# Accumulate flags of the idle-time filler matmuls that share the wide PSUM tile with real work

A Trainium2 kernel in Tile, reviewed for correctness before it was run.

## The reference

~~~python
import math
import jax, jax.numpy as jnp
from jax import lax
import numpy as np
D_MODEL = 1024
BATCH = 1
SEQ = 512
DEPTH = 2
DEC_BATCH = 1
DEC_SEQ = 64
PAST_LEN = 512
CHUNK = 64
C_CONV = D_MODEL // 2
CONV_WIDTH = 31
HEAD_DIM = 64
N_HEADS = (D_MODEL // 2) // HEAD_DIM
N_KV_HEADS = 2
GROUP = N_HEADS // N_KV_HEADS
ATTN_WIDTH = N_HEADS * HEAD_DIM
MIX_WIDTH = C_CONV + ATTN_WIDTH
N_IDX_HEADS = 8
IDX_DIM = 64
TOPK_MAX = 256
ROPE_THETA = 10000.0
QUERY_BLOCK = 128
D_FF = -(-8 * D_MODEL // (3 * 256)) * 256
IN_DIM = 2 * C_CONV + (N_HEADS + 2 * N_KV_HEADS) * HEAD_DIM + N_IDX_HEADS * IDX_DIM + IDX_DIM + N_IDX_HEADS
ALPHA = (2 * DEPTH) ** 0.25
BETA = (8 * DEPTH) ** -0.25
ATTN_SCALE = HEAD_DIM ** -0.5
IDX_SCALE = IDX_DIM ** -0.5
IDX_HEAD_SCALE = N_IDX_HEADS ** -0.5
LN_EPS = 1e-5
kernel_name = "hybrid_conv_dsa_stream_step"
def layer_norm(x, g, b):
    xf = x.astype(jnp.float32)
    mu = jnp.mean(xf, axis=-1, keepdims=True)
    var = jnp.mean(jnp.square(xf - mu), axis=-1, keepdims=True)
    y = (xf - mu) * lax.rsqrt(var + LN_EPS) * g.astype(jnp.float32) + b.astype(jnp.float32)
    return y.astype(x.dtype)
def rope(x, pos):
    half = x.shape[-1] // 2
    inv = ROPE_THETA ** (-jnp.arange(half, dtype=jnp.float32) / half)
    ang = pos.astype(jnp.float32)[:, None] * inv[None, :]
    cos = jnp.cos(ang)[None, :, None, :]
    sin = jnp.sin(ang)[None, :, None, :]
    xf = x.astype(jnp.float32)
    x1, x2 = xf[..., :half], xf[..., half:]
    return jnp.concatenate([x1 * cos - x2 * sin, x2 * cos + x1 * sin], axis=-1).astype(x.dtype)
def conv_mixer(u, conv_state, conv_w, conv_b, ln_g, ln_b):
    full = jnp.concatenate([conv_state.astype(u.dtype), u], axis=1)
    y = lax.conv_general_dilated(full, conv_w[:, None, :].astype(u.dtype), window_strides=(1,),
                                 padding='VALID', dimension_numbers=('NWC', 'WIO', 'NWC'),
                                 feature_group_count=C_CONV) + conv_b
    y = jax.nn.silu(layer_norm(y, ln_g, ln_b))
    return y, full[:, -(CONV_WIDTH - 1):]
def dsa_attention(q, k, v, qi, ki, wi, q_pos, topk):
    B, T = q.shape[0], q.shape[1]
    S = k.shape[1]
    qb = min(QUERY_BLOCK, T)
    nb = T // qb
    key_chunk = jnp.arange(S, dtype=jnp.int32) // CHUNK
    ki32 = ki.astype(jnp.float32)
    bidx = jnp.arange(B)[:, None, None]
    def block(args):
        q_b, qi_b, wi_b, pos_b = args
        q_chunk = pos_b // CHUNK
        admit = key_chunk[None, :] <= q_chunk[:, None]
        dots = jnp.einsum('bqhd,bsd->bqhs', qi_b.astype(jnp.float32), ki32) * IDX_SCALE
        score = jnp.einsum('bqh,bqhs->bqs', wi_b.astype(jnp.float32), jax.nn.relu(dots))
        score = jnp.where(admit[None], score, -jnp.inf)
        _, idx = lax.top_k(score, topk)
        valid = (idx // CHUNK) <= q_chunk[None, :, None]
        kg = k[bidx, idx].astype(jnp.float32)
        vg = v[bidx, idx].astype(jnp.float32)
        qg = q_b.reshape(B, qb, N_KV_HEADS, GROUP, HEAD_DIM).astype(jnp.float32)
        logits = jnp.einsum('bqgrd,bqkgd->bqgrk', qg, kg) * ATTN_SCALE
        logits = jnp.where(valid[:, :, None, None, :], logits, -jnp.inf)
        p = jax.nn.softmax(logits, axis=-1)
        o = jnp.einsum('bqgrk,bqkgd->bqgrd', p, vg)
        return o.reshape(B, qb, ATTN_WIDTH).astype(q.dtype)
    def split(a):
        return jnp.moveaxis(a.reshape((B, nb, qb) + a.shape[2:]), 1, 0)
    out = lax.map(block, (split(q), split(qi), split(wi), q_pos.reshape(nb, qb)))
    return jnp.moveaxis(out, 0, 1).reshape(B, T, ATTN_WIDTH)
def trunk_layer(x, conv_state, k_past, v_past, ki_past,
                w_in, conv_w, conv_b, cln_g, cln_b, w_o, ln1_g, ln1_b,
                w_gate_up, w_down, ln2_g, ln2_b):
    B, T, _ = x.shape
    past = k_past.shape[1]
    pos = jnp.arange(T, dtype=jnp.int32) + past
    sizes = (C_CONV, C_CONV, ATTN_WIDTH, N_KV_HEADS * HEAD_DIM, N_KV_HEADS * HEAD_DIM,
             N_IDX_HEADS * IDX_DIM, IDX_DIM, N_IDX_HEADS)
    points = [sum(sizes[:i + 1]) for i in range(len(sizes) - 1)]
    h = x @ w_in
    a, g, q, k, v, qi, ki, wi = jnp.split(h, points, axis=-1)
    u = a * jax.nn.sigmoid(g)
    conv_out, new_conv = conv_mixer(u, conv_state, conv_w, conv_b, cln_g, cln_b)
    q = rope(q.reshape(B, T, N_HEADS, HEAD_DIM), pos)
    k = rope(k.reshape(B, T, N_KV_HEADS, HEAD_DIM), pos)
    v = v.reshape(B, T, N_KV_HEADS, HEAD_DIM)
    qi = rope(qi.reshape(B, T, N_IDX_HEADS, IDX_DIM), pos)
    ki = rope(ki[:, :, None, :], pos)[:, :, 0]
    wi = wi * IDX_HEAD_SCALE
    k_all = jnp.concatenate([k_past.astype(k.dtype), k], axis=1)
    v_all = jnp.concatenate([v_past.astype(v.dtype), v], axis=1)
    ki_all = jnp.concatenate([ki_past.astype(ki.dtype), ki], axis=1)
    topk = min(TOPK_MAX, k_all.shape[1] // 4)
    attn_out = dsa_attention(q, k_all, v_all, qi, ki_all, wi, pos, topk)
    mix = jnp.concatenate([conv_out, attn_out], axis=-1) @ w_o
    x = layer_norm(ALPHA * x + mix, ln1_g, ln1_b)
    gate, up = jnp.split(x @ w_gate_up, 2, axis=-1)
    ffn = (jax.nn.silu(gate) * up) @ w_down
    x = layer_norm(ALPHA * x + ffn, ln2_g, ln2_b)
    return x, k, v, ki, new_conv
def setup_inputs(seed: int = 0) -> dict:
    key = jax.random.key(seed)
    ks = jax.random.split(key, 20)
    def nrm(k, shape, s):
        return jax.random.normal(k, shape, jnp.float32) * s
    return {
        "x_prompt": nrm(ks[0], (BATCH, SEQ, D_MODEL), 1.0),
        "x_sample": nrm(ks[1], (DEC_BATCH, DEC_SEQ, D_MODEL), 1.0),
        "cache_k": nrm(ks[2], (DEPTH, DEC_BATCH, PAST_LEN, N_KV_HEADS, HEAD_DIM), 1.0),
        "cache_v": nrm(ks[3], (DEPTH, DEC_BATCH, PAST_LEN, N_KV_HEADS, HEAD_DIM), 1.0),
        "cache_k_idx": nrm(ks[4], (DEPTH, DEC_BATCH, PAST_LEN, IDX_DIM), 1.0),
        "state_conv": nrm(ks[5], (DEPTH, DEC_BATCH, CONV_WIDTH - 1, C_CONV), 0.5),
        "w_in": nrm(ks[6], (DEPTH, D_MODEL, IN_DIM), D_MODEL ** -0.5),
        "conv_w": nrm(ks[7], (DEPTH, CONV_WIDTH, C_CONV), CONV_WIDTH ** -0.5),
        "conv_b": nrm(ks[8], (DEPTH, C_CONV), 0.02),
        "conv_ln_g": 1.0 + nrm(ks[9], (DEPTH, C_CONV), 0.02),
        "conv_ln_b": nrm(ks[10], (DEPTH, C_CONV), 0.02),
        "w_o": nrm(ks[11], (DEPTH, MIX_WIDTH, D_MODEL), MIX_WIDTH ** -0.5 * BETA),
        "ln1_g": 1.0 + nrm(ks[12], (DEPTH, D_MODEL), 0.02),
        "ln1_b": nrm(ks[13], (DEPTH, D_MODEL), 0.02),
        "w_gate_up": nrm(ks[14], (DEPTH, D_MODEL, 2 * D_FF), D_MODEL ** -0.5),
        "w_down": nrm(ks[15], (DEPTH, D_FF, D_MODEL), D_FF ** -0.5 * BETA),
        "ln2_g": 1.0 + nrm(ks[16], (DEPTH, D_MODEL), 0.02),
        "ln2_b": nrm(ks[17], (DEPTH, D_MODEL), 0.02),
    }
def reference(x_prompt, x_sample, cache_k, cache_v, cache_k_idx, state_conv,
              w_in, conv_w, conv_b, conv_ln_g, conv_ln_b, w_o, ln1_g, ln1_b,
              w_gate_up, w_down, ln2_g, ln2_b):
    Bp = x_prompt.shape[0]
    dt = x_prompt.dtype
    empty_kv = jnp.zeros((Bp, 0, N_KV_HEADS, HEAD_DIM), dt)
    empty_ki = jnp.zeros((Bp, 0, IDX_DIM), dt)
    zero_conv = jnp.zeros((Bp, CONV_WIDTH - 1, C_CONV), dt)
    hp, hs = x_prompt, x_sample
    kp, vp, kip, cp = [], [], [], []
    ksl, vsl, kisl, csl = [], [], [], []
    for l in range(DEPTH):
        w = (w_in[l], conv_w[l], conv_b[l], conv_ln_g[l], conv_ln_b[l], w_o[l],
             ln1_g[l], ln1_b[l], w_gate_up[l], w_down[l], ln2_g[l], ln2_b[l])
        hp, k1, v1, ki1, c1 = trunk_layer(hp, zero_conv, empty_kv, empty_kv, empty_ki, *w)
        hs, k2, v2, ki2, c2 = trunk_layer(hs, state_conv[l], cache_k[l], cache_v[l], cache_k_idx[l], *w)
        kp.append(k1); vp.append(v1); kip.append(ki1); cp.append(c1)
        ksl.append(k2); vsl.append(v2); kisl.append(ki2); csl.append(c2)
    return (hp, hs,
            jnp.stack(kp), jnp.stack(vp), jnp.stack(kip), jnp.stack(cp),
            jnp.stack(ksl), jnp.stack(vsl), jnp.stack(kisl), jnp.stack(csl))
_drawn_inputs = setup_inputs
def setup_inputs(seed=0):
    import zlib
    import numpy as np
    out = dict(_drawn_inputs(seed))
    spreads = {}
    factors = {'conv_b': 6.432, 'conv_ln_g': 8.0, 'conv_ln_b': 8.0, 'cache_k': 2.758}
    for name, (base, spread) in spreads.items():
        noise = np.random.default_rng([zlib.crc32(name.encode()), seed]).standard_normal(out[name].shape)
        drawn = base * np.exp(spread * noise) if base else spread * noise
        out[name] = __import__('jax').numpy.asarray(drawn.astype(out[name].dtype))
    for name, factor in factors.items():
        out[name] = (out[name] * factor).astype(out[name].dtype)
    return out
~~~

## The kernel before

This version passed the check below.

Parts that the change does not touch are left out, as marked.

~~~python
import heapq
import math
import re
import numpy as np
import concourse.bass as bass
import concourse.tile as tile
from concourse import mybir
from concourse._compat import with_exitstack
F32 = mybir.dt.float32
F32R = mybir.dt.float32r
AF = mybir.ActivationFunctionType
OP = mybir.AluOpType
PSUM = bass.MemoryType.PSUM
P = 128
D = 1024
KD = D // P
NP = 512
NS = 64
T = NP + NS
HT = T // 2
DEPTH = 2
PAST = 512
CC = 512
NCT = CC // P
CW = 31
PAD = CW - 1
HD = 64
NH = 8
IH = 8
DFF = 2816
NF = DFF // P
FH = NF // 2
LN_EPS = 1e-5
ALPHA = (2 * DEPTH) ** 0.25
ATTN_SCALE = HD ** -0.5
IDX_SCALE = HD ** -0.5
IDX_HEAD_SCALE = IH ** -0.5
TOPK_P = 128
TOPK_S = 144
NEG = -1e30
NOT_ADMITTED = -1e38
TAKEN = -3e38
TAKEN_BELOW = -2e38
PH = 8
CB = P // PH
PADS = 32 // PH
CIN = (NP + NS) // PH + 2 * PADS
COUT = CIN - PADS
CJ = 40 // PH
I_S = NP // PH + PADS
UW = PH * CIN
CWID = PH * COUT
WB = CWID // 2
O_CB, O_CG, O_CBE = 0, NCT * PH, NCT * PH + NCT
O_G1 = NCT * PH + 2 * NCT
O_B1, O_G2, O_B2 = O_G1 + KD, O_G1 + 2 * KD, O_G1 + 3 * KD
NPRM = O_G1 + 4 * KD
T_QI, T_GA, T_Q, T_K, T_V = 0, 4, 12, 16, 17
KW_M = HD + IH
PARTS = (8, 8, 6)
GA_FIRST = 2
SEL = ((128, 64, 192), (192, 128, 320), (320, 128, 448), (448, 128, 576))
FEED, CONVLN, TOPK, ATT1, TOPK2, ATT, CONV, NEXT = 0, 180000, 200000, 250000, 270000, 300000, 500, 1000000
class View:
    def __init__(self, tile, part, idx, real, runs=None):
        self.tile, self.part, self.idx, self.real, self._runs = tile, part, idx, real, runs
    def _new(self, part, idx, step):
        return View(self.tile, part, idx, lambda: step(self.real()), None if idx is not None else self.runs())
    def runs(self):
        if self._runs is None:
            i = np.unique(self.idx)
            cut = np.flatnonzero(np.diff(i) > 1)
            self._runs = list(zip(i[np.r_[0, cut + 1]].tolist(), (i[np.r_[cut, len(i) - 1]] + 1).tolist()))
        return self._runs
    def columns(self):
        return sum(b - a for a, b in self.runs()) if self.idx is None else self.idx.size
    def __getitem__(self, key):
        key = key if isinstance(key, tuple) else (key,)
        if self.idx is None:
            return self._new(self.part, None, lambda ap: ap[key])
        a, b, _ = key[0].indices(self.part[1] - self.part[0])
        return self._new((self.part[0] + a, self.part[0] + b), self.idx[key[1:]], lambda ap: ap[key])
    def rearrange(self, pattern, **sizes):
# ... lines 84 to 87 left out
        known, flat = dict(sizes), []
        for names, n in zip(sides[0][1:], self.idx.shape):
            rest = math.prod(known[x] for x in names if x in known)
            known.update({x: n // rest for x in names if x not in known})
# ... lines 92 to 94 left out
        return self._new(self.part, x.reshape([math.prod(known[n] for n in names) for names in sides[1][1:]]), step)
    def bitcast(self, dt):
        return self._new(self.part, self.idx, lambda ap: ap.bitcast(dt))
    def unsqueeze(self, d):
        return self._new(self.part, np.expand_dims(self.idx, d - 1), lambda ap: ap.unsqueeze(d))
    def to_broadcast(self, shape):
        return self._new(self.part, np.broadcast_to(self.idx, shape[1:]), lambda ap: ap.to_broadcast(shape))
    def meets(self, part, runs):
        mine = self.runs()
# ... lines 104 to 109 left out
class Held:
    def __init__(self, pool, shape, dt, tag, name, bufs):
        self.pool, self.shape, self.dt, self.tag, self.name, self.bufs = pool, list(shape), dt, tag, name, bufs
        self.place, self.ap, self.left, self.end, self.seen, self.turn = None, None, 0, 0.0, [], None
class Pool_:
    def __init__(self, pool, bufs, in_turn):
        self.pool, self.bufs, self.in_turn, self.count = pool, bufs, in_turn, {}
    def tile(self, shape, dt, tag=None, name=None, bufs=None):
        t = Held(self.pool, shape, dt, tag or name, name, bufs or self.bufs)
        if self.in_turn or t.tag in IN_TURN:
            t.turn = self.count[t.tag] = self.count.get(t.tag, -1) + 1
        idx = np.arange(math.prod(shape[1:])).reshape(shape[1:])
        return View(t, (0, shape[0]), idx, lambda: t.ap)
IN_TURN = ("pt", "a", "p", "r", "w", "tap")
class Op:
# ... lines 125 to 130 left out
TABLES = {AF.Exp: "exp", AF.Silu: "silu", AF.Sigmoid: "sigmoid", AF.Sqrt: "sqrt"}
HOP, TABLE_LOAD, TABLE_LEAD = 0.2, 1.283, 0
class Plan:
    def __init__(self, tc):
        self.tc, self.prio, self.ops, self.psum, self.dram = tc, 0, [], [], []
        self.tensor, self.vector, self.scalar, self.gpsimd = (Recorder(self, x) for x in
                                                              ("tensor", "vector", "scalar", "gpsimd"))
        self.sync = Recorder(self, "sync")
        self.either = Recorder(self, "vector", "gpsimd")
    def pool(self, ctx, name, bufs=1, in_turn=False, **kw):
        pool = ctx.enter_context(self.tc.tile_pool(name=name, bufs=1, **kw))
        if kw.get("space") == PSUM:
            self.psum.append(pool)
        elif kw:
            self.dram.append(pool)
        return Pool_(pool, bufs, in_turn)
    def record(self, engines, method, args, kw):
        op = Op()
# ... lines 149 to 153 left out
        for v, write in views:
            t = v.tile
            op.tiles[id(t)] = t
            for who, part, runs, wrote in t.seen:
                if (write or wrote) and who is not op and v.meets(part, runs):
                    waits.add(who)
        for v, write in views:
            t = v.tile
            if write:
                t.seen = [x for x in t.seen if x[0] is op or not v.covers(x[1], x[2])]
            t.seen.append((op, v.part, v.runs(), write))
        op.waits = waits
# ... lines 166 to 169 left out
    def price(self, engine, op, views):
        if op.method == "dma_start":
            v = views[0][0]
            op.nbytes = 4 * v.columns() * (v.part[1] - v.part[0])
            src = [v for v, write in views if not write]
            op.generate = 0.63 if src and src[0].tile.pool not in self.dram else 0.45
            return 0.05
        outs = [v for v, w in views if w]
        ins = [v for v, w in views if not w]
        n = outs[0].columns()
        if engine == "tensor":
            if op.method == "transpose":
                return 0.107
            if n == 1:
                return 0.081
            slow = n if n >= P else (n + P) / 2
            return slow / 2400 * (1 if ins[0].tile.dt == F32R and ins[1].tile.dt == F32R else 4)
        psum = any(any(v.tile.pool is p for p in self.psum) for v, _ in views)
        if engine == "vector":
            if op.method in ("max", "match_replace"):
# ... lines 190 to 202 left out
    def schedule(self):
        names = ("tensor", "vector", "scalar", "gpsimd", "sync")
        free = dict.fromkeys(names, 0.0)
        soon, ready = {e: [] for e in names}, {e: [] for e in names}
# ... lines 207 to 213 left out
        def place(t):
            key = (id(t.pool), t.tag)
            ring = places.setdefault(key, [0.0] * t.bufs)
            i = min(range(t.bufs), key=ring.__getitem__)
            return key, i, ring[i] if t.turn in (None, turns.get(key, 0)) else math.inf
        for op in self.ops:
# ... lines 220 to 223 left out
        while len(order) < len(self.ops):
            now, e = math.inf, None
            for x in names:
                while soon[x] and soon[x][0][3].done is not None:
                    heapq.heappop(soon[x])
                while ready[x] and ready[x][0][2].done is not None:
                    heapq.heappop(ready[x])
                if ready[x] or soon[x]:
                    t = free[x] if ready[x] else max(free[x], soon[x][0][0])
                    if t < now:
                        now, e = t, x
            assert e, f"the plan is stuck: { {k[1]: len(v) for k, v in parked.items()} }"
            while soon[e] and soon[e][0][0] <= now:
                _, p, q, op = heapq.heappop(soon[e])
                if op.done is None:
                    heapq.heappush(ready[e], (p, q, op))
            if not ready[e]:
                continue
            op = heapq.heappop(ready[e])[2]
            if op.method == "dma_start" and dma > now + 3:
                offer(op, dma - 3)
                continue
            if len(op.engines) > 1:
                o = next(x for x in op.engines if x != e)
                if max(free[o], now) + op.cost[o] < now + op.cost[e]:
                    offer(op, max(free[o], now) + 0.01, (e,))
                    offer(op, now, (o,))
                    continue
            if e == "scalar" and op.table not in (None, table):
                near = [x for x in ready[e] if x[2].done is None and x[2].table in (None, table)
                        and x[0] < op.prio + TABLE_LEAD and all(t.place is not None or place(t)[2] <= now
                                                                for t in x[2].tiles.values())]
                if near:
                    heapq.heappush(ready[e], (op.prio, op.seq, op))
                    op = min(near)[2]
            new = [(t, *place(t)) for t in op.tiles.values() if t.place is None]
            late = max(new, key=lambda x: x[3], default=None)
            if late and late[3] > now:
                if late[3] < math.inf:
                    offer(op, late[3], (e,))
                else:
                    parked.setdefault(late[1], []).append((op, e))
                continue
            for t, key, i, _ in new:
                t.place = i
                places[key][i] = math.inf
                turns[key] = turns.get(key, 0) + 1
            free[e] = now + op.cost[e]
            if e == "scalar" and op.table not in (None, table):
                free[e] += TABLE_LOAD
                table = op.table
            end = free[e]
            if op.method == "dma_start":
                free[e] = now + op.generate
                dma = max(dma, free[e] + 0.65) + op.nbytes / 360e3
                end = dma + 0.7
            op.done = (now, end, e)
            order.append(op)
            for t in op.tiles.values():
                t.left -= 1
                t.end = max(t.end, end)
                if not t.left:
                    key = (id(t.pool), t.tag)
                    places[key][t.place] = t.end + HOP
                    for x, on in parked.pop(key, ()):
                        offer(x, t.end + HOP, (on,))
            for x in op.next:
                hop = 0.0 if x.engines == op.engines == ("tensor",) else 0.06 if x.engines == op.engines else HOP
                when[x.seq] = max(when.get(x.seq, 0.0), end + hop)
                left[x.seq] -= 1
                if not left[x.seq]:
                    offer(x, when[x.seq])
        return order
    def filled(self, order):
        free, ended, place_end, out = dict.fromkeys(("tensor", "vector", "scalar", "gpsimd", "sync"), 0.0), {}, {}, []
        late = {"tensor": 0.2, "vector": 0.09, "scalar": 0.1, "gpsimd": 0.2, "sync": 0.0}
        dma, table, begun = 0.0, None, False
        one = self.spacing(self.ops[-1], P, True)
        for op in order:
            e = op.done[2]
            t = free[e]
            for w in op.waits:
                if w.done[2] != e:
                    t = max(t, ended[w.seq] + 0.1)
                elif e != "tensor":
                    t = max(t, ended[w.seq] + 0.02)
            for x in op.tiles.values():
                last = place_end.get((id(x.pool), x.tag, x.place))
                if last and last[0] is not x:
                    t = max(t, last[1] + 0.1)
            if op.method == "dma_start":
                free[e] = t + op.generate
                dma = max(dma, free[e] + 0.65) + op.nbytes / 300e3
                end = dma + 1.2
            else:
                cost = op.cost[e]
                if e == "tensor":
                    views = [v for v in op.args if isinstance(v, View)]
                    cost = self.spacing(op, views[0].columns(), F32R not in (views[1].tile.dt, views[2].tile.dt))
                    n = int((t - free[e]) / (one + 0.08)) if t - free[e] > 0.4 else 0
                    if not begun:
                        n, begun = int((t - 1.0) / one), True
                    out += [None] * n
                if e == "scalar" and op.table not in (None, table):
                    t += TABLE_LOAD
                    table = op.table
                free[e] = t + cost
                end = t + cost + late[e]
            out.append(op)
            ended[op.seq] = end
            for x in op.tiles.values():
                key = (id(x.pool), x.tag, x.place)
                last = place_end.get(key)
                place_end[key] = x, max(end, last[1]) if last and last[0] is x else end
        return out
    def spacing(self, op, n, full):
        if op.method == "transpose":
            return 0.111
        if n == 1:
            return 0.16
        return 2 * max(0.111, 0.0065 + 0.000875 * n) if full else max(0.111, 0.0065 + 0.0004375 * n)
    def issue(self):
        nc = self.tc.nc
        take = lambda v: v.real() if isinstance(v, View) else v
        with self.tc.manual_schedule():
            idle = None
            for op in self.filled(self.schedule()):
                if op is None:
                    out, cols, ones = self.filler
                    if idle is None:
                        t = out
                        idle = t.pool.tile(t.shape, t.dt, tag=f"{t.tag}.0", name=t.name, bufs=1)
                    nc.tensor.matmul(idle[:, cols], take(ones), take(ones), start=True, stop=True)
                    continue
                for t in op.tiles.values():
                    if t.ap is None:
                        tag = f"{t.tag}.{t.place}"
                        t.ap = t.pool.tile(t.shape, t.dt, tag=tag, name=t.name, bufs=1)
                        if t.tag == self.filler[0].tag:
                            idle = t.ap
                engine = getattr(nc, op.done[2])
                getattr(engine, op.method)(*map(take, op.args), **{k: take(v) for k, v in op.kw.items()})
@with_exitstack
def stream_step(ctx, tc, ins, outs):
    ctx.enter_context(tc.nc.allow_low_precision(reason="float32r parts"))
    nc = Plan(tc)
    const = nc.pool(ctx, "const")
    state = nc.pool(ctx, "state")
    wp = nc.pool(ctx, "wp", 4)
    slot = nc.pool(ctx, "slot", in_turn=True)
    work = nc.pool(ctx, "work", 2)
    small = nc.pool(ctx, "small", 4)
    pb = nc.pool(ctx, "pb", 3, space=PSUM)
    pw = nc.pool(ctx, "pw", space=PSUM)
    dram = nc.pool(ctx, "dram", 2, space=bass.MemoryType.DRAM)
    X = state.tile([P, KD, T], F32, name="X")
    XH = state.tile([P, KD, T], F32R, name="XH")
    XL = state.tile([P, KD, T], F32R, name="XL")
    cos = const.tile([P, T], F32, name="cos")
    sin = const.tile([P, T], F32, name="sin")
    ident = const.tile([P, P], F32, name="ident")
    ones = const.tile([P, P], F32, name="ones")
    bias0 = const.tile([P, P], F32, name="bias0")
    eyes = const.tile([P, CB], F32, name="eyes")
    H = (slice(0, HT), slice(HT, T))
    class at:
        def __init__(self, p):
            self.p = p
        def __enter__(self):
            self.old = nc.prio
            nc.prio = self.p
        def __exit__(self, *a):
            nc.prio = self.old
    def f(x):
        return x.bitcast(F32)
    BANKS = {"b": 3, "a": 2, "p": 1}
    def bank(name, tag="b"):
        return pb.tile([P, 512], F32, tag=tag, name=name, bufs=BANKS[tag])
    def wide(name):
        return pw.tile([P, 1024], F32, tag="w", name=name)
    def sl(i, name, shape=(P, T), dt=F32R):
        return slot.tile(list(shape), dt, tag=f"s{i}", name=name)
    def tmp(name, tag, n=T, bufs=2):
        return work.tile([P, n], F32, tag=tag, name=name, bufs=bufs)
    def probs(name):
        return tmp(name, "r", T, 3)
    for h in range(2):
        for k in range(0, KD, 2):
            nc.sync.dma_start(X[:, k:k + 2, H[h]], ins["xT"][:, k:k + 2, H[h]])
    nc.sync.dma_start(cos, ins["cos"])
    nc.sync.dma_start(sin, ins["sin"])
    nc.sync.dma_start(ident, ins["ident"])
    nc.sync.dma_start(eyes, ins["eyes"])
    nc.gpsimd.memset(ones, 1.0)
    nc.filler = Held(pw.pool, [P, 1024], F32, "w", "idle", 1), slice(512 + WB, 512 + WB + P), ones
    nc.gpsimd.memset(bias0, 0.0)
    nc.gpsimd.memset(bias0[0:64, 64:128], NEG)
    for h in range(2):
        for k in range(KD):
            nc.scalar.activation(XH[:, k, H[h]], X[:, k, H[h]], AF.Copy)
            nc.vector.tensor_sub(XL[:, k, H[h]], X[:, k, H[h]], f(XH[:, k, H[h]]))
    def weight(src, n):
        raw = wp.tile([P, KD * P], F32, tag="raw", name="raw", bufs=2)
        hi = wp.tile([P, KD * P], F32R, tag="whi", name="whi")
        lo = wp.tile([P, KD * P], F32R, tag="wlo", name="wlo")
        nc.sync.dma_start(raw[:, :n], src)
        nc.scalar.activation(hi[:, :n], raw[:, :n], AF.Copy)
        nc.either.tensor_sub(lo[:, :n], raw[:, :n], f(hi[:, :n]))
        return hi, lo
    def products(ws, rhs, order="each", ms=None, cols=None, tags="ba", take=None):
        nk = len(rhs)
        ms = ms or [P] * len(ws)
        cols = cols or [H] * len(ws)
        out = [[None, None] for _ in ws]
        def mm3(i, k, h):
            hi, lo = ws[i]
            m, c = ms[i], cols[i][h]
            for j, (a, b) in enumerate(((hi, 0), (hi, 1), (lo, 0))):
                nc.tensor.matmul(out[i][h][:m, :c.stop - c.start], a[:, k * m:(k + 1) * m], rhs[k][b][:, c],
                                 start=(k == 0 and j == 0), stop=(k == nk - 1 and j == 2))
        if order == "each":
            for i in range(len(ws)):
                for h in range(len(cols[i])):
                    out[i][h] = bank("prod", tags[h])
                    for k in range(nk):
                        mm3(i, k, h)
        else:
            for h in range(2):
                for i in range(len(ws)):
                    out[i][h] = bank("prod", ("bbb", "aap")[h][i])
                steps = [(i, k) for i in range(len(ws)) for k in range(nk)]
                if order == "first":
                    steps.sort(key=lambda x: x[1])
                for i, k in steps:
                    mm3(i, k, h)
                if take:
                    for i in range(len(ws)):
                        take(i, h, out[i][h])
        return out
    xs = [(XH[:, k, :], XL[:, k, :]) for k in range(KD)]
    class Moments:
        def __init__(self, s1, s2, count, n, tiles, dst):
            self.s, self.count, self.n, self.tiles, self.dst = (s1, s2), count, n, tiles, dst
            self.m = n // tiles
        def stats(self):
            m, tiles, count = self.m, self.tiles, self.count
            ps = wide("stats")
            for b, c in ((0, 496), (1, 504)):
                for i in range(tiles):
                    nc.tensor.matmul(ps[:m, c + i:c + i + 1], self.s[b][:, i * m:(i + 1) * m], ones[:, 0:1],
                                     start=True, stop=True)
            self.st = st = small.tile([P, 2, 8], F32, tag="st", name="st", bufs=2)
            msq = small.tile([P, 8], F32, tag="msq", name="msq", bufs=2)[:m, :tiles]
            nmu, rstd = st[:m, 0, :tiles], st[:m, 1, :tiles]
            nc.vector.tensor_scalar(nmu, ps[:m, 496:496 + tiles], -1.0 / count, None, op0=OP.mult)
            nc.vector.tensor_mul(msq, nmu, nmu)
            nc.vector.scalar_tensor_tensor(rstd, ps[:m, 504:504 + tiles], 1.0 / count, msq,
                                           op0=OP.mult, op1=OP.subtract)
# ... lines 482 to 484 left out
        def spread(self, b):
# ... lines 486 to 488 left out
            for i in range(tiles):
                o = 512 * (i // per) + i % per * m
                nc.tensor.matmul(ps[:, o:o + m], self.st[:m, b, i:i + 1].to_broadcast([m, P]), ident[:m, :m], start=True, stop=True)
            for a in range(0, n, per * m):
                nc.scalar.activation(dst[:, a:a + per * m], ps[:, a // (per * m) * 512:][:, :per * m], AF.Copy)
    class Sums:
        def __init__(self):
            self.s1 = slot.tile([P, UW], F32, tag="u0", name="s1")[:, :T]
            self.s2 = slot.tile([P, UW], F32, tag="u1", name="s2")[:, :T]
        def add(self, m, h, last=False):
            x = X[:, m, H[h]]
            a, b = self.s1[:, H[h]], self.s2[:, H[h]]
            if m == 0:
                ps = bank("shift")
                nc.tensor.matmul(ps[:, :HT], ones, x, start=True, stop=True)
                nc.vector.scalar_tensor_tensor(x, ps[:, :HT], -1.0 / P, x, op0=OP.mult, op1=OP.add)
                if h == 0:
                    self.c = slot.tile([P, UW], F32, tag="u2", name="shift")[:, :T]
# ... lines 507 to 532 left out
    def residual(prm, wsrc, nk, rhs, og, ob, alpha, last=False):
        s = Sums()
        def take(m, h, ps):
            x = X[:, m, H[h]]
            if m == 0:
# ... lines 538 to 542 left out
        for m in range(KD - 3):
            out = products([weight(wsrc[m], nk * P)], rhs)[0]
            for h in range(2):
                take(m, h, out[h])
        ws = [weight(wsrc[m], nk * P) for m in range(KD - 3, KD)]
        urgent = nc.prio - 3000
        warm = small.tile([P, 1], F32, tag="warm", name="warm", bufs=2)
        for k in (nk // 2 - 1, nk - 1):
            nc.scalar.activation(warm, f(rhs[k][0][:, T - 1:T]), AF.Sqrt, bias=ones[:, 0:1], scale=0.0)
        def finish(i, h, ps):
            with at(urgent + 300 * h + 50 * i):
                take(KD - 3 + i, h, ps)
                if i == 2:
                    s.norm(prm, og, ob, h, last)
        products(ws, rhs, "last", take=finish)
    def rope(ps, out, rows=P, cols=H, pieces=((0, 0, T),)):
        a = cols[0].start
        h = tmp("rope_h", "rope_h")[:, :T - a]
        hs = tmp("rope_s", "rope_s")[:, :T - a]
        for p, c in zip(ps, cols):
            d, n = slice(c.start - a, c.stop - a), c.stop - c.start
            if rows == P:
# ... lines 565 to 575 left out
    LO, UP = slice(0, 64), slice(64, 128)
    HALF = (LO, UP)
    def layer(l):
# ... lines 579 to 584 left out
        def convolve(c):
            wv = slot.tile([P, PH, CJ * PH], F32, tag="wv", name="wv")
            nc.sync.dma_start(wv, ins["cw"][l, c])
            v = slot.tile([P, PH, CIN], F32, tag=f"c{c}", name=f"v{c}")
            ud = dram.tile([P, PH, CIN], F32, tag="ud", name="ud")
# ... lines 590 to 593 left out
            for b in range(PH):
                sw = tmp("taps", "tap", CJ * P)
                shape = [P, CJ * PH, CB]
                nc.gpsimd.tensor_mul(sw.rearrange("p (a b) -> p a b", b=CB), eyes.unsqueeze(1).to_broadcast(shape),
                                     wv[:, b, :].unsqueeze(2).to_broadcast(shape))
                o = b // 4 * 512 + b % 4 * COUT
                for j in range(CJ):
                    nc.tensor.matmul(ps[:, o:o + COUT], sw[:, j * P:(j + 1) * P], v[:, b, j:j + COUT],
                                     start=(j == 0), stop=(j == CJ - 1))
            y = slot.tile([P, PH, COUT], F32, tag=f"u{c}", name=f"y{c}")
# ... lines 604 to 608 left out
        def convolved(c, y):
            byph = slot.tile([P, PH, COUT], F32, tag=f"c{c}", name=f"c{c}")
            yd = dram.tile([P, PH, COUT], F32, tag="yd", name="yd")
# ... lines 612 to 615 left out
        def conv_sums():
# ... lines 617 to 620 left out
            for c in range(4):
                acc = cs[c]
                if c == 0:
                    shift = slot.tile([P, UW], F32, tag="u0", name="cshift")[:, :CWID]
                    ps = wide("cshift")
                    for h in range(2):
                        nc.tensor.matmul(ps[:, 512 * h:512 * h + WB], ones, acc[:, h * CWID // 2:(h + 1) * CWID // 2],
                                         start=True, stop=True)
                    for h in range(2):
                        nc.scalar.activation(shift[:, h * WB:(h + 1) * WB], ps[:, 512 * h:512 * h + WB], AF.Copy,
# ... lines 631 to 633 left out
                if c == 1:
                    s1 = slot.tile([P, UW], F32, tag="u1", name="cs1")[:, :CWID]
# ... lines 636 to 638 left out
                if c == 2:
                    s2 = slot.tile([P, UW], F32, tag="u2", name="cs2")[:, :CWID]
# ... lines 641 to 645 left out
        def glu(c, pg, pa):
            u = slot.tile([P, PH, CIN], F32, tag=f"u{c}", name=f"u{c}")
# ... lines 648 to 665 left out
        def params():
            prm.append(slot.tile([P, NPRM], F32, tag="prm", name="prm"))
            nc.sync.dma_start(prm[0], ins["prm"][:, l, :])
        if GA_FIRST:
            p0, p1, p2 = products([wl(T_GA), wl(T_GA + 1), wl(T_GA + 2)], xs, "first")
            params()
            glu(0, p0, p1)
# ... lines 673 to 678 left out
        def index_queries(j):
            ps = products([wl(T_QI + j)], xs, cols=[one], tags="bb")[0]
            rope(ps, qs[j], cols=one, pieces=((0, 0, NP - P), (NP - NS, NP - P, NS)))
        for j in (0, 1):
            index_queries(j)
        ps = products([weight(ins["w_kw"][l], KD * KW_M)], xs, ms=[KW_M], tags="bb")[0]
        wt = tmp("wt", "sg")
        for h in range(2):
            nc.scalar.activation(wt[64:72, H[h]], ps[h][64:72, :HT], AF.Copy)
        ki = rope(ps, sl(12, "ki", dt=F32), 64)
        nc.sync.dma_start(outs["ki"][l], ki[0:64, :])
        for j in (2, 3):
# ... lines 691 to 694 left out
        for i, (a, n, s) in enumerate(SEL):
            nc.tensor.transpose(pt[:n, 8 * i:8 * i + 8], wt[64:72, a:a + n], ident[64:72, 64:72])
        wtok = small.tile([P, 32], F32, tag="wtok", name="wtok", bufs=1)
        nc.vector.tensor_scalar(wtok[:64, :8], pt[:64, :8], IDX_HEAD_SCALE, IDX_SCALE, op0=OP.mult, op1=OP.mult)
        nc.vector.tensor_scalar(wtok[:, 8:], pt[:, 8:32], IDX_HEAD_SCALE, IDX_SCALE, op0=OP.mult, op1=OP.mult)
        sel, chosen_in = [], []
        def score(i):
            a, n, s = SEL[i]
            whole = slot.tile([P, max(s, 2 * P)], F32, tag=f"sel{i}", name=f"sel{i}")
            sc = whole[:, :s]
            if i == 3:
                pn = [bank("dots_new", x) for x in "pb"]
                for j in range(IH // 2):
                    for e, r in enumerate(HALF):
                        nc.tensor.matmul(pn[e][:, j * NS:(j + 1) * NS], qs[j][r, NP - P:], ki[r, NP:], start=True, stop=True)
            for j in range(IH // 2):
                q = qs[j][:, a - P:a - P + n]
                ps = [bank("dots", "a") for _ in HALF]
                for c in range(0, s if i < 3 else NP, 256):
                    for e, r in enumerate(HALF):
                        d = slice(c, min(c + 256, s))
                        nc.tensor.matmul(ps[e][:n, d], q[r], ki[r, d], start=True, stop=i < 3)
                        if i == 3:
                            nc.tensor.matmul(ps[e][:, d], qs[j][r, NP - P:], kps[r, d], start=False, stop=True)
                for e in range(2):
                    h = 2 * j + e
# ... lines 721 to 739 left out
        def take_best(tiles):
            for r in range(TOPK_S // 8):
                for i in tiles:
# ... lines 743 to 748 left out
                    m8 = small.tile([P, 8], F32, tag=f"m8{i}", name="m8", bufs=1)
# ... lines 750 to 758 left out
        b3 = slot.tile([P, 4 * P], F32, tag="bias3", name="bias3")
# ... lines 760 to 773 left out
        ps = products([wl(T_K)], xs, tags="bb")[0]
        kt = rope(ps, sl(8, "kt", dt=F32))
        nc.sync.dma_start(outs["k"][l], kt)
        ps = products([wl(T_V)], xs, tags="bb")[0]
# ... lines 778 to 781 left out
        vt = slot.tile([P, 5, P], F32, tag="vt", name="vt")
        pv, pn = bank("vtr"), bank("vtr")
        for t in range(4):
            nc.tensor.transpose(pv[:, t * P:(t + 1) * P], vf[:, t * P:(t + 1) * P], ident)
        nc.tensor.transpose(pn[:NS, :P], vf[:, NP:], ident)
        nc.scalar.activation(vt[:, 0:4, :].rearrange("p a b -> p (a b)"), pv, AF.Copy)
        nc.scalar.activation(vt[0:NS, 4, :], pn[:NS, :P], AF.Copy)
        qs = [rope(products([wl(T_Q + j)], xs, tags="bb")[0], sl(4 + j, f"q{j}", dt=F32)) for j in range(4)]
        qsm = slot.tile([P, 4 * NS], F32, tag="qsm", name="qsm")
        for j in range(4):
            nc.gpsimd.tensor_copy(qsm[:, j * NS:(j + 1) * NS], qs[j][:, NP:])
        vp = slot.tile([P, 4, P], F32, tag="vp", name="vp")
# ... lines 794 to 799 left out
        def logits(t, us):
            s = (t + 1) * P if t < 4 else PAST + NS
            if us[0] == 0:
                state_[t] = (small.tile([P, NH], F32, tag="sums", name="sums", bufs=2),
                             small.tile([P, NH], F32, tag="mx", name="mx", bufs=2),
                             tmp("o", "sg"))
            sums, mx, _ = state_[t]
            if t < 4:
                ps = [bank("qk", "a") for _ in us]
                w = s if s <= 256 else s // 2
                for c in range(0, s, w):
                    for x, u in enumerate(us):
                        r = HALF[u % 2]
                        nc.tensor.matmul(ps[x][:, c:c + w], qs[u // 2][r, t * P:(t + 1) * P], kt[r, c:c + w],
                                         start=True, stop=True)
            else:
                ps = []
                for u in us:
                    r = HALF[u % 2]
                    x = wide("qk")
                    q = qsm[r, u // 2 * P:(u // 2 + 1) * P]
                    nc.tensor.matmul(x[:, :PAST], q, kp[r], start=True, stop=True)
                    nc.tensor.matmul(x[:, PAST:s], q, kt[r, NP:], start=True, stop=True)
                    ps.append(x)
            out = []
# ... lines 825 to 831 left out
        def values(t, u, pr):
# ... lines 833 to 837 left out
            for b in range(nb):
                nc.tensor.transpose(pp[:, b * P:(b + 1) * P], pr[:, b * P:(b + 1) * P], ident)
            nc.scalar.activation(pt[:, :nb * P], pp[:, :nb * P], AF.Copy)
            if t == 4:
                pn = bank("pp", "p")
                nc.tensor.transpose(pn[:NS, :P], pr[:, PAST:s], ident)
                ptn = tmp("ptn", "nmu", HT)[:, :P]
                nc.scalar.activation(ptn[:NS], pn[:NS, :P], AF.Copy)
# ... lines 846 to 850 left out
            for b in range(nb):
                nc.tensor.matmul(pv, pt[:, b * P:(b + 1) * P], (vt if t < 4 else vp)[:, b, gd],
                                 start=(b == 0), stop=(b == t))
            if t == 4:
                nc.tensor.matmul(pv, ptn[:NS], vt[:NS, 4, :], start=False, stop=True)
            if u % 4 != 3:
                return
            po = state_["po"]
            rs = small.tile([P, 4], F32, tag="rs", name="rs", bufs=2)
# ... lines 860 to 877 left out
            for i in range(no):
                nc.tensor.transpose(pm[:, i * P:(i + 1) * P], o[:, i * P:(i + 1) * P], ident)
            src = pm[:, :4 * n].rearrange("p (i q) -> p i q", i=4)
            hi, lo = XH[:, 4:8, t * P:t * P + n], XL[:, 4:8, t * P:t * P + n]
# ... lines 882 to 924 left out
        for part, nf in enumerate(PARTS):
# ... lines 926 to 938 left out
            if part == 0:
                pg, pu, pg1 = products([wg(0), wu(0), wg(1)], xs, "first")
                gated(pg, pu, 0)
                pu = products([wu(1)], xs)[0]
# ... lines 943 to 964 left out
_OUTS = {
# ... lines 966 to 968 left out
def _layout(x_prompt, x_sample, cache_k, cache_v, cache_k_idx, state_conv, w_in, conv_w, conv_b, conv_ln_g,
# ... lines 970 to 972 left out
    a["xT"] = x.T.reshape(KD, P, T).transpose(1, 0, 2)
    def tiles(w, cols):
        w = w[:, :, cols]
        return w.reshape(DEPTH, -1, P, len(cols) // P, P).transpose(0, 3, 2, 1, 4).reshape(DEPTH, len(cols) // P, P, -1)
    qi0, ki0 = 2 * CC + 512 + 256, 2 * CC + 512 + 256 + 512
    cols = list(range(qi0, ki0))
    ga = []
    for c in range(NCT):
# ... lines 981 to 986 left out
    kv = list(range(q0 + 512, q0 + 512 + 256))
    a["w_in"] = np.concatenate([tiles(w_in, np.array(cols)), tiles(w_in, np.array(ga + qs + kv))], axis=1)
    a["w_kw"] = w_in[:, :, ki0:].reshape(DEPTH, KD, P, KW_M).transpose(0, 2, 1, 3).reshape(DEPTH, P, KD * KW_M)
    heads = [0, 4, 1, 5, 2, 6, 3, 7]
# ... lines 991 to 1000 left out
    a["prm"] = np.concatenate([
        np.tile(conv_b.reshape(DEPTH, NCT * PH, CB), (1, 1, PH)).transpose(2, 0, 1),
# ... lines 1003 to 1020 left out
    a["eyes"] = np.tile(np.eye(CB, dtype=np.float32), (PH, 1))
# ... lines 1022 to 1029 left out
def build(shapes):
    import concourse.bacc as bacc
    nc = bacc.Bacc("TRN2", target_bir_lowering=False, num_devices=1)
    ins = {k: nc.dram_tensor(f"in_{k}", s, F32, kind="ExternalInput").ap() for k, s in shapes.items()}
    outs = {k: nc.dram_tensor(f"out_{k}", s, F32, kind="ExternalOutput").ap() for k, s in _OUTS.items()}
    with tile.TileContext(nc, schedule_with_timeline_sim=True) as tc:
        stream_step(tc, ins, outs)
    return nc
def kernel(**inputs):
    from concourse.bass_utils import run_bass_kernel_spmd
    arrays = _layout(**{k: np.asarray(v) for k, v in inputs.items()})
    nc = build({k: v.shape for k, v in arrays.items()})
    r = run_bass_kernel_spmd(nc, [{f"in_{k}": v for k, v in arrays.items()}], core_ids=[0])
    o = {k: np.asarray(r.results[0][f"out_{k}"]) for k in _OUTS}
# ... lines 1044 to 1053 left out
~~~

## The change

`Plan.issue` fills predicted gaps on the tensor engine with throwaway matmuls of `ones` by `ones`, written to spare columns of the current wide PSUM tile, so that the engine stays busy. The change keeps `start=True` only on the dedicated tile that exists before any real wide tile. Fillers that land in a live wide tile now run with `start=False`, so they no longer clear the written-bits of a bank in which a real accumulation may be open. `skip_group_check=True` marks these matmuls as not an accumulation group of their own.

~~~diff
--- before.py
+++ after.py
@@ -351,10 +351,10 @@
                 if op is None:
                     out, cols, ones = self.filler
                     if idle is None:
                         t = out
-                        idle = t.pool.tile(t.shape, t.dt, tag=f"{t.tag}.0", name=t.name, bufs=1)
-                    nc.tensor.matmul(idle[:, cols], take(ones), take(ones), start=True, stop=True)
+                        first = idle = t.pool.tile(t.shape, t.dt, tag=f"{t.tag}.0", name=t.name, bufs=1)
+                    nc.tensor.matmul(idle[:, cols], take(ones), take(ones), start=idle is first, stop=True, skip_group_check=True)
                     continue
                 for t in op.tiles.values():
                     if t.ap is None:
                         tag = f"{t.tag}.{t.place}"
~~~

## The check

The check is the build for the chip, then a run in the instruction-level simulator with its race detector on. The run must end, and the outputs must be finite and agree with the reference within bounds. The ways it can end:

A. it passes
B. a data race: two accesses to the same memory (SBUF, PSUM or DRAM) that nothing orders, a PSUM bank conflict among them
C. a semaphore race: a wait that different increments can meet, or an increment or clear that is not ordered with a wait and can change what the wait sees
D. deadlock or hang: instructions wait on each other for ever, whether the build finds the cycle, the simulator stops, or the run times out
E. NaN or inf turns up in an output or on the way
F. wrong values: finite, but they differ from the reference by more than the check allows
G. a read of memory that was never written or still holds another tile's data, or an access out of bounds
H. the build refuses the kernel: no space, an operand or instruction that the hardware rules do not allow, or a check of the builder such as low-precision accumulation
I. the chip stops the program with an error

## The review, before the run

**Is `first` always bound?** It is assigned only inside `if idle is None`. If a real "w" tile set `idle = t.ap` before any filler, `idle is first` would raise an unbound-name error. `filled` inserts `int((t - 1.0) / one)` fillers ahead of the first tensor op. That op waits for DMAs of `X` and weights (0.7 to 1.2 us of tail each) and for the splits into parts. `one` is about 0.237 us, so the count is well above zero. Each wide tile with visible uses is first written by a matmul, so none should exist earlier. Safe.

**Columns.** `CIN` is 80, `COUT` 76, `CWID` 608 and `WB` 304. The fillers write 816:944, all in the second bank of the tile.
- Convolution ends at 512 + 4*76 = 816.
- `cshift` ends at 512 + 304 = 816.
- The logits of tile 4 end at 576.
- The statistics use 496:512, in the first bank.
- `spread` hides `per`; 304 columns per bank fits its 512-column step and ends at 816.

No visible reader touches 816:944, so the filler sums reach no output.

**Written-bits of real groups.** By the Trainium skill's PSUM page, a starting matmul clears the bits of the whole 2 KiB bank, while a non-starting one changes only the columns it writes. The new filler is therefore gentler than the old one. A convolution group in the second bank (`start=(j == 0)`, five taps) keeps its bits if a filler falls between two taps. Visible real groups in the wide tile begin with `start=True`, so none relies on the fillers to clear a bank. The order from `filled(self.schedule())` is unchanged, so real results should equal the earlier passing ones.

**What the fillers accumulate onto.** This deserves the least trust. A live tile may not have written its second bank yet: `stats` writes only 496:512, then the engine idles during the vector work. A filler there adds to 816:944 as an earlier tile's filler left it, if the bits are still set. The "w" ring has one slot, so the bytes are the same. The fillers on `first` ran with `start=True` and wrote 128.0 over exactly those columns.

Afterwards each bit is either set over finite data or cleared by a real start, in which case the filler overwrites. NaN is never added. Ten thousand fillers would reach only 1.28e6, finite and exact in fp32.

The remaining risk is that the simulator counts accumulation as a read and objects to bytes owned by the earlier tile, or that it poisons a slot on reuse. The output is passed as a destination only and the written-bits follow the physical bank, so a refusal seems less likely than not.

**Ordering.** The first operation on a new wide tile still waits for the old tile's accessors, fillers included. `idle = t.ap` is set while that operation is being issued, so a filler never makes the first write to a real tile. Matmuls on the tensor engine run in program order. Scalar or vector reads of the second bank are ordered against fillers by the same bank tracking as before. No semaphore or explicit wait changed.

**Builder.** `start=idle is first` is a plain bool. A non-starting, stopping matmul outside an open group would offend a group check, and `skip_group_check=True` is the natural exemption. If the keyword were unknown the build would fail, but it looks like a real option. The old `start=True, stop=True` filler in the same positions passed.

**Operands.** `ones` is filled by `memset` before use and its dtype and shape are unchanged: 128 by 128 fp32 into 128 columns of one bank.

**Numerics, slots, deadlock.** No tile, slot count or dependency of real work changes.

Chances: A 0.70, B 0.03, C 0.01, D 0.02, E 0.05, F 0.03, G 0.10, H 0.05, I 0.01.

Forecast: A.

## The result

The version read memory that it had not written, or went out of bounds.

~~~text
RuntimeError: Attempt to read data for psum tensor spread_3620 (id: 197) accessed memory that's potentially conflicting with
  - spread_3410 (line 361, id: 189)
~~~

## The repair

A later version passed the same check. Against the failing version:

~~~diff
--- before.py
+++ after.py
@@ -340,27 +340,30 @@
         if op.method == "transpose":
             return 0.111
         if n == 1:
             return 0.16
         return 2 * max(0.111, 0.0065 + 0.000875 * n) if full else max(0.111, 0.0065 + 0.0004375 * n)
     def issue(self):
         nc = self.tc.nc
         take = lambda v: v.real() if isinstance(v, View) else v
         with self.tc.manual_schedule():
-            idle = None
+            t, cols, ones = self.filler
+            idle, due, group = t.pool.tile(t.shape, t.dt, tag=f"{t.tag}.0", name=t.name, bufs=1), 0, False
             for op in self.filled(self.schedule()):
                 if op is None:
-                    out, cols, ones = self.filler
-                    if idle is None:
-                        t = out
-                        first = idle = t.pool.tile(t.shape, t.dt, tag=f"{t.tag}.0", name=t.name, bufs=1)
-                    nc.tensor.matmul(idle[:, cols], take(ones), take(ones), start=idle is first, stop=True, skip_group_check=True)
+                    due += 1
+                while due and not group:
+                    nc.tensor.matmul(idle[:, cols], take(ones), take(ones), start=True, stop=True)
+                    due -= 1
+                if op is None:
                     continue
+                if op.method == "matmul" and op.args[0].tile.tag == self.filler[0].tag:
+                    group = not op.kw["stop"]
                 for t in op.tiles.values():
                     if t.ap is None:
                         tag = f"{t.tag}.{t.place}"
                         t.ap = t.pool.tile(t.shape, t.dt, tag=tag, name=t.name, bufs=1)
                         if t.tag == self.filler[0].tag:
                             idle = t.ap
                 engine = getattr(nc, op.done[2])
                 getattr(engine, op.method)(*map(take, op.args), **{k: take(v) for k, v in op.kw.items()})
 @with_exitstack
~~~

## Why

**The fault.** The line at fault is `nc.tensor.matmul(idle[:, cols], take(ones), take(ones), start=idle is first, stop=True, skip_group_check=True)`. Its `start` is true only on the dedicated first tile. On every real wide tile the filler is a non-starting matmul, which adds where the written-bit is set. The Trainium skill's PSUM page states that rule: add where set, overwrite where clear. An add reads the old contents, so the filler reads its own destination.

**Where it reads.** The columns are `slice(512 + WB, 512 + WB + P)`. With `WB` = 304 they are 816:944, in the second bank of a `[P, 1024]` fp32 tile. No visible real matmul writes them, so in the code shown only fillers fill them.

**How the message arises.** Wide tiles share one tag in a pool of one buffer, so successive tiles take the same bytes.

1. `spread_3410` holds the slot, and 816:944 are presumably written through it. In the visible code only a filler does that.
2. `spread_3620` takes the slot. Setting `idle = t.ap` points later fillers at it.
3. A filler with `start=False` reaches 816:944, which no visible real matmul has written through `spread_3620`. The bits are still set unless a real start in the second bank has cleared them. With the bits set, the matmul reads bytes that still belong to `spread_3410`.

The message fits this. It is a read through `spread_3620`, in conflict with `spread_3410`. Counting from the hunk header at 351, line 361 is `t.ap = t.pool.tile(...)`, where real tiles are allocated. Real reads and writes did not change, and the version before passed, so the changed filler line is what made the read.

**The repair.** The deciding part is `start=True, stop=True` on every filler. A starting matmul overwrites its destination and does not read it. This is a cure: the read no longer exists. The version before also had `start=True` on every filler, and it passed.

`due`, `group` and `group = not op.kw["stop"]` concern a different hazard. A starting filler clears the bits of its whole bank. If it falls between two taps of a convolution group in that bank, the next tap overwrites the partial sum. The repair holds fillers back until the last wide-tile matmul issued has `stop` true, then emits them before the next operation.

These lines have no part in the refused read. The version before lacked them and passed, so no run shows that they were needed here. They do keep a starting filler from falling inside an open group on the wide tile, however the schedule falls, as long as groups there do not interleave.

Allocating `idle` before the loop replaces the `if idle is None` branch and gives the new `while` a bound tile. Dropping `skip_group_check=True` goes with the starting flag. Neither removes the read.

A smaller repair would restore the old matmul line alone. Apart from the unused name `first`, that is the version before, which passed.

**Not settled.** The message names tiles, not the reading instruction, so the filler is inferred. Whether the checker consults the written-bits, or takes any non-starting matmul as a read of its destination, is not shown. The body of `spread` is partly left out, so whether each of these two tiles had a real start in its second bank is not shown. Why no earlier wide tile was refused, and which tiles held the slot between the two named, is not shown either.

## On a chip

Probably only the checker objects. The Trainium skill's PSUM page says the chip does not guard the written-bits and simply adds where a bit is set, and no visible code reads columns 816:944, so a stale, finite sum there would reach no output. This rests on that page and the visible code; no run on a chip is shown.

## The review in hindsight

The review named the cause and chose another letter. It called "What the fillers accumulate onto" the place of least trust and wrote of "bytes owned by the earlier tile", yet gave G 0.10 and forecast A.

The step that went wrong was: "The output is passed as a destination only and the written-bits follow the physical bank, so a refusal seems less likely than not." It had just named the risk that accumulation counts as a read, and then leaned on the matmul's output being only a destination. A set bit points the other way: it turns the write into an add, and an add needs the old value.

The sentence "The 'w' ring has one slot, so the bytes are the same" was used as comfort, because the old bytes are finite. Ownership of bytes by tile is a separate question from their value, and one shared slot is exactly what makes the bytes the earlier tile's.

"No visible reader touches 816:944" holds for the outputs, which is what it was used for, but it leaves out the filler itself, which the change had made a reader. The code was enough to see it: `start=idle is first` is false on each real tile, `idle = t.ap` moves the fillers to a new tile, and no visible line writes those columns of that tile before the first filler. The checks of columns, `first` and ordering were sound, but closed other risks.

## What to carry to other kernels

When a matmul changes from starting to non-starting, treat its destination as an input from then on. For each tile it may land in, find the starting matmul that wrote those columns through that same tile, the start in their bank that left their written-bits clear, or the memset to 0 of those columns through that same tile that the PSUM page gives as the other idiom. Finite old data is not enough: a read of bytes left by an earlier tile in a reused slot can be refused even when nothing later reads the sum. To protect an open accumulation from a starting matmul in its bank, move that matmul outside the group, as the passing repair does.
